# A change to a kernel

A Trainium2 kernel in Tile. Each change is traced through the code before it is run; then its result is given, and at the end why.

## The inputs

From the reference program:

~~~python
D_MODEL = 1024
BATCH = 1
SEQ = 1024
DEPTH = 2
CTX_LEN = 256
GRID_W = 64
N_EVEN = (DEPTH + 1) // 2
N_ODD = DEPTH // 2
NORM_EPS = 1e-6
F32 = jnp.float32
LRU_WIDTH = D_MODEL
LRU_HEADS = 8
LRU_HEAD_DIM = LRU_WIDTH // LRU_HEADS
LRU_CONV = 4
LRU_C = 8.0
S5_WIDTH = D_MODEL // 2
S5_GROUP = 16
S5_GROUPS = S5_WIDTH // S5_GROUP
S5_STATE = 64
S5_DT_MIN = 1e-3
S5_DT_MAX = 1e-1
EVEN_SPLITS = (LRU_WIDTH, 2 * LRU_WIDTH, 2 * LRU_WIDTH + S5_WIDTH)
EVEN_IN = 2 * LRU_WIDTH + 2 * S5_WIDTH
EVEN_MIX = LRU_WIDTH + S5_WIDTH
MLA_HEADS = 8
MLA_Q_RANK = 384
MLA_KV_RANK = 256
MLA_NOPE = 128
MLA_ROPE = 64
MLA_V = 128
MLA_WIDTH = MLA_HEADS * MLA_V
MLA_SPLITS = (MLA_Q_RANK, MLA_Q_RANK + MLA_KV_RANK, MLA_Q_RANK + MLA_KV_RANK + MLA_ROPE)
MLA_IN = MLA_Q_RANK + MLA_KV_RANK + MLA_ROPE + MLA_WIDTH
MLA_SCALE = 1.0 / math.sqrt(MLA_NOPE + MLA_ROPE)
ROPE_AXIS = MLA_ROPE // 2
ROPE_BASE = 10000.0
Q_BLOCK = 128
kernel_name = 'hybrid_rglru_s5_mla_prefix_dit'
~~~

The reference program's inputs, by name, type and shape:

~~~text
x: float32 [1, 1024, 1024]
c: float32 [1, 1024]
ctx: float32 [1, 256, 1024]
c_ctx: float32 [1024]
norm_g: float32 [2, 1024]
mod_w: float32 [2, 1024, 3072]
mod_b: float32 [2, 3072]
ev_w_in: float32 [1, 1024, 3072]
lru_conv_w: float32 [1, 4, 1024]
lru_conv_b: float32 [1, 1024]
lru_wr: float32 [1, 2, 8, 128, 128]
lru_br: float32 [1, 2, 1024]
lru_wi: float32 [1, 2, 8, 128, 128]
lru_bi: float32 [1, 2, 1024]
lru_lam: float32 [1, 2, 1024]
s5_lam_re: float32 [1, 2, 32, 64]
s5_lam_im: float32 [1, 2, 32, 64]
s5_log_dt: float32 [1, 2, 32, 64]
s5_b_re: float32 [1, 2, 32, 64, 16]
s5_b_im: float32 [1, 2, 32, 64, 16]
s5_c_re: float32 [1, 2, 32, 16, 64]
s5_c_im: float32 [1, 2, 32, 16, 64]
s5_d: float32 [1, 32, 16]
s5_glu_w: float32 [1, 512, 512]
s5_glu_b: float32 [1, 512]
ev_w_out: float32 [1, 1536, 1024]
mla_w_in: float32 [1, 1024, 1728]
mla_q_norm: float32 [1, 384]
mla_w_uq: float32 [1, 384, 1536]
mla_kv_norm: float32 [1, 256]
mla_w_ukv: float32 [1, 256, 2048]
mla_w_out: float32 [1, 1024, 1024]
final_g: float32 [1024]
~~~

## The kernel

This version passes the check below. Parts that the changes do not touch are left out, as marked.

~~~python
import math
from contextlib import ExitStack
import numpy as np
import concourse.bass as bass
import concourse.tile as tile
from concourse import mybir
F32 = mybir.dt.float32
F32R = mybir.dt.float32r
AF = mybir.ActivationFunctionType
ALU = mybir.AluOpType
PSUM = bass.MemoryType.PSUM
DRAM = bass.MemoryType.DRAM
NCTX, NLAT, NT = 256, 1024, 1280
BLK = ((0, 256), (256, 512), (768, 512))
SEG = ((0, 256, 1), (256, 1024, 0))
CH, NCH = 8, 160
EXT = NCH + 32
MAGIC = 1.5 * 2.0 ** 23
TWO_PI = float(np.float32(6.283185))
ONE_PI = TWO_PI / 2
INV_2PI = 1.0 / (2.0 * math.pi)
C1 = 6.28125
C2 = float(np.float32(np.round((2 * math.pi - C1) * 2 ** 21) / 2 ** 21))
C3 = 2 * math.pi - C1 - C2
EPS = 1e-6
SCALE = 1.0 / math.sqrt(192.0)
def shape_constants():
    ident = np.eye(128, dtype=np.float32)
    d = np.repeat(np.arange(2), 64)[:, None]
    j = 7 - np.arange(8)[None, :]
# ... lines 31 to 39 left out
    dmask[:, 0] = np.eye(16)
    inv = np.float32(10000.0) ** (-np.arange(0, 32, 2, dtype=np.float32) / np.float32(32))
    t = np.arange(NLAT)
    row = (t // 64).astype(np.float32)[:, None] * inv
    col = (t % 64).astype(np.float32)[:, None] * inv
    cosr, sinr = [], []
    for a in (row, col):
        cosr += [np.cos(a).T, np.cos(a).T]
        sinr += [-np.sin(a).T, np.sin(a).T]
    cosr, sinr = np.concatenate(cosr, 0), np.concatenate(sinr, 0)
    rope = np.stack([np.concatenate([cosr, cosr], 0), np.concatenate([sinr, sinr], 0)], 1)
    return {
        "ident": ident, "sel": np.tile(np.eye(32, 2, dtype=np.float32), (4, 1)), "kpow": kpow, "tau": tau,
        "dmask": dmask.reshape(128, 16), "rope": rope.astype(np.float32),
    }
N1_ORDER = (6, 0, 1, 2, 3, 4, 5, 7)
ROPE_ORDER = np.concatenate([np.arange(0, 16), np.arange(32, 48), np.arange(16, 32), np.arange(48, 64)])
def lay_out(x, c, ctx, c_ctx, norm_g, mod_w, mod_b, ev_w_in, lru_conv_w, lru_conv_b, lru_wr, lru_br,
            lru_wi, lru_bi, lru_lam, s5_lam_re, s5_lam_im, s5_log_dt, s5_b_re, s5_b_im, s5_c_re, s5_c_im,
            s5_d, s5_glu_w, s5_glu_b, ev_w_out, mla_w_in, mla_q_norm, mla_w_uq, mla_kv_norm, mla_w_ukv,
            mla_w_out, final_g):
    def chan(a):
        return a.reshape(*a.shape[:-1], -1, 128)
    def wtiles(w, n=128):
        k, m = w.shape
        return w.reshape(k // 128, 128, m // n, n).transpose(2, 1, 0, 3)
    def states(a):
        return a[0].transpose(0, 2, 1).reshape(128, 32)
    out = {}
    out["xT"] = np.concatenate([ctx[0], x[0]], 0).T.reshape(8, 128, NT)
    out["cT"] = np.stack([c[0], c_ctx], 0).reshape(2, 8, 128).transpose(2, 1, 0)
    out["mod_w"] = mod_w
    out["mod_b"] = mod_b.reshape(2, 3, 8, 128).transpose(3, 0, 1, 2)
    out["gains"] = np.concatenate([
        norm_g.reshape(2, 8, 128).transpose(2, 0, 1).reshape(128, 16), final_g.reshape(8, 128).T,
        mla_q_norm[0].reshape(3, 128).T, mla_kv_norm[0].reshape(2, 128).T,
        s5_glu_b[0].reshape(4, 128).T], 1)
    out["w_in"] = wtiles(ev_w_in[0])
    out["lru"] = np.concatenate([
        lru_conv_w[0].reshape(4, 8, 128).transpose(2, 1, 0),
        lru_conv_b[0].reshape(8, 128).T[:, :, None],
        lru_lam[0].reshape(2, 8, 128).transpose(2, 1, 0),
        np.stack([lru_br[0], lru_bi[0]], 1).reshape(4, 8, 128).transpose(2, 1, 0)], 2)
    out["gate_w"] = np.stack([lru_wr[0], lru_wi[0]], 1).reshape(4, 8, 128, 128).transpose(1, 2, 0, 3)
    out["s5p"] = np.stack([states(s5_lam_re), states(s5_lam_im), states(s5_log_dt)], 1)
    out["s5bc"] = np.stack(
        [a[0].transpose(0, 2, 1, 3).reshape(128, 32, 16) for a in (s5_b_re, s5_b_im)]
        + [a[0].transpose(0, 3, 1, 2).reshape(128, 32, 16) for a in (s5_c_re, s5_c_im)], 1)
    dd = s5_d[0].reshape(8, 4, 16).transpose(1, 2, 0)
    out["s5d"] = np.stack([dd, dd], 1).reshape(128, 8)
    out["glu_w"] = wtiles(s5_glu_w[0])
    out["w_out"] = wtiles(ev_w_out[0])
    wi = mla_w_in[0]
    kr = wi[:, 640:704][:, ROPE_ORDER]
    out["mla_in"] = wtiles(np.concatenate([kr, kr, wi[:, 384:640], wi[:, :384], wi[:, 704:]], 1))
    uq = mla_w_uq[0].reshape(384, 8, 192)
    out["w_uq"] = wtiles(np.concatenate(
        [uq[:, :, :128].reshape(384, 1024), uq[:, :, 128:][:, :, ROPE_ORDER].reshape(384, 512)], 1))
    ukv = mla_w_ukv[0].reshape(256, 8, 256)
    out["w_uk"] = wtiles(ukv[:, :, :128].reshape(256, 1024))
    out["w_uv"] = wtiles(ukv[:, :, 128:].reshape(256, 1024), 256)
    out["w_o"] = wtiles(mla_w_out[0])
    out.update(shape_constants())
    return {k: np.ascontiguousarray(v) for k, v in out.items()}
class Kernel:
    def __init__(self, ctx, tc, t):
        self.tc, self.nc, self.t = tc, tc.nc, t
        self.const = ctx.enter_context(tc.tile_pool(name="const", bufs=1))
        self.dram = ctx.enter_context(tc.tile_pool(name="dram", bufs=1, space=DRAM))
        self.n = 0
        self.last = self.extra = None
        self.vk = "s5"
    def pool(self, name, side="left"):
        return self.tc.alloc_tile_pool(name=name, bufs=1, side=side, reuse_waits="tile")
    def tl(self, pool, shape, tag, bufs, dtype=F32):
        self.n += 1
        return pool.tile(shape, dtype, name=f"{tag}_{self.n}", tag=tag, bufs=bufs)
    def big(self, shape=(128, NT), dtype=F32, name="b"):
        self.n += 1
        return self.slots.tile(list(shape), dtype, name=f"{name}_{self.n}", tag="big", bufs=11)
    def far(self, shape=(128, NT), dtype=F32, name="f"):
        self.n += 1
        return self.rslots.tile(list(shape), dtype, name=f"{name}_{self.n}", tag="far", bufs=16)
    def more(self, shape=(128, NT), dtype=F32, name="m"):
        if self.extra is None:
            return self.big(shape, dtype, name)
        self.n += 1
        return self.extra.tile(list(shape), dtype, name=f"{name}_{self.n}", tag="more", bufs=7)
    def qslot(self, shape, dtype=F32, name="q"):
        self.n += 1
        return self.rslots.tile(list(shape), dtype, name=f"{name}_{self.n}", tag="q", bufs=9)
    def bslot(self, shape=(128, NT), dtype=F32, name="s"):
        self.n += 1
        return self.bp.tile(list(shape), dtype, name=f"{name}_{self.n}", tag="b", bufs=8)
    def bank(self, shape, tag, bufs):
        n = math.prod(shape[1:])
        p = self.tl(self.ps, [128, 512], tag, bufs)[:, 0:n]
        if len(shape) == 2:
            return p
        names = "abc"[:len(shape) - 1]
        return p.rearrange(f"p ({' '.join(names)}) -> p {' '.join(names)}", **dict(zip(names, shape[1:])))
    def split(self, raw, pool, tag, bufs, shape):
        nc = self.nc
        self.n += 1
        hi = pool.tile(shape, F32R, name=f"{tag}_hi_{self.n}", tag=tag + "h", bufs=bufs)
        nc.scalar.copy(hi, raw)
        lo = pool.tile(shape, F32R, name=f"{tag}_lo_{self.n}", tag=tag + "l", bufs=bufs)
        nc.vector.tensor_sub(lo, raw, hi.bitcast(F32))
        return hi, lo
    def weights(self, src, k, n=128):
        nc = self.nc
        self.n += 1
        raw = self.wp.tile([128, k, n], F32, name=f"wraw_{self.n}", tag="wraw", bufs=1)
        nc.sync.dma_start(raw, src)
        return self.split(raw, self.wp, "w", 2, [128, k, n])
    def mm3(self, out, w, x, start, stop):
        mm = self.nc.tensor.matmul
        mm(out, w[0], x[0], start=start, stop=False)
        mm(out, w[0], x[1], start=False, stop=False)
        mm(out, w[1], x[0], start=False, stop=stop)
    def table(self, *a, **k):
        if self.last is None:
            self.last = self.nc.scalar.activation(*a, **k)
        else:
            with self.tc.issue_after(self.last.ins):
                self.last = self.nc.scalar.activation(*a, **k)
    def load_const(self):
        nc, t = self.nc, self.t
        def ld(name):
            a = self.const.tile(list(t[name].shape), F32, name=f"c_{name}", tag=f"c_{name}")
            nc.sync.dma_start(a, t[name])
            return a
        self.cT = ld("cT")
# ... lines 173 to 178 left out
        self.ones = c.tile([128, 128], F32, name="ones")
        nc.vector.memset(self.ones, 1.0)
        self.eps = c.tile([128, 1], F32, name="eps")
        nc.vector.memset(self.eps, EPS)
        self.half_pi = c.tile([128, 1], F32, name="half_pi")
        nc.vector.memset(self.half_pi, math.pi / 2)
        self.cs = c.tile([128, 8, 32], F32, name="cs")
        nc.vector.memset(self.cs, 0.0)
        nc.scalar.activation(self.cs[:, :, 0:2], self.cT, AF.Silu)
        self.gneg = c.tile([128, 29], F32, name="gneg")
        nc.vector.tensor_scalar(self.gneg, self.gains[:, 0:29], -1.0, None, ALU.mult)
        self.mod = {}
        for layer, part in ((0, 0), (0, 1), (0, 2), (1, 0), (1, 1), (1, 2)):
            self.mod[layer, part] = c.tile([128, 2, 8], F32, name=f"mod{layer}{part}")
    def mod_load(self, runs, alloc):
        nc, t = self.nc, self.t
        tiles = []
        for j in range(4):
            m = alloc([128, 2, 512], name="mw")
            c0 = 0
            for layer, part, k0, nk in runs:
                a = part * 1024 + 128 * k0
                nc.sync.dma_start(m[:, :, c0:c0 + 128 * nk],
                                  t["mod_w"][layer, 256 * j:256 * j + 256, a:a + 128 * nk].rearrange("(a p) c -> p a c", a=2))
                c0 += 128 * nk
            tiles.append(m)
        return tiles
    def mod_unit(self, runs, tiles, alloc, tag="s5", bufs=2):
        nc = self.nc
        pm = self.bank([128, 512], tag, bufs)
        for kt in range(8):
            g = 32 * (kt % 4)
            nc.tensor.matmul(pm[g:g + 32, :], self.cs[:, kt, :], tiles[kt // 2][:, kt % 2], start=(kt < 4), stop=(kt >= 4))
        row = alloc([128, 512], name="mrow")
        nc.vector.tensor_copy(row, pm)
        pt = self.bank([128, 4, 2], tag, bufs)
        for cc in range(4):
            nc.tensor.matmul(pt[:, cc], row[:, 128 * cc:128 * cc + 128], self.sel, start=True, stop=True)
        c0 = 0
        for layer, part, k0, nk in runs:
            for i in range(2):
                nc.vector.tensor_add(self.mod[layer, part][:, i, k0:k0 + nk], pt[:, c0:c0 + nk, i],
                                     self.mod_b[:, layer, part, k0:k0 + nk])
            c0 += nk
    def norm_scale(self, layer, k0, nk):
        sc = self.mod[layer, 1]
        g = self.gneg[:, 8 * layer + k0:8 * layer + k0 + nk]
        for i in range(2):
            self.nc.vector.scalar_tensor_tensor(sc[:, i, k0:k0 + nk], sc[:, i, k0:k0 + nk], 1.0, g, ALU.add, ALU.mult)
    def neg_rstd(self, banks, r, n):
        nc = self.nc
        for ps, s, z in banks:
            nc.scalar.activation(r[:, s:s + z], ps, AF.Ln, bias=self.eps, scale=1.0 / n)
        for ps, s, z in banks:
            e = r[:, s:s + z]
            t = self.row((128, z))
            nc.scalar.activation(e, e, AF.Exp, scale=-0.5)
            nc.scalar.activation(t, e, AF.Square, scale=math.sqrt(0.5 / n))
            nc.vector.scalar_tensor_tensor(t, ps, n * EPS, t, ALU.add, ALU.mult)
            nc.vector.scalar_tensor_tensor(e, t, -1.5, e, ALU.add, ALU.mult)
        return r
    def column_sums(self, acc, n=NT, tag="g", bufs=3):
        blocks = BLK if n == NT else [(s, min(512, n - s)) for s in range(0, n, 512)]
        banks = []
        for s, z in blocks:
            p = self.bank([128, z], tag, bufs)
            self.nc.tensor.matmul(p, self.ones, acc[:, s:s + z], start=True, stop=True)
            banks.append((p, s, z))
        return banks
    def s5_small(self):
        nc, t, c, sp = self.nc, self.t, self.const, self.sp
        tt, ts, stt = nc.vector.tensor_tensor, nc.vector.tensor_scalar, nc.vector.scalar_tensor_tensor
        LR, LI, LD = self.s5p[:, 0], self.s5p[:, 1], self.s5p[:, 2]
        sm = sp.tile([128, 12, 32], F32, name="s5small")
        dt, lr, th, n_, u, den, nr, fr, fi, x1, x2 = (sm[:, i] for i in range(11))
        self.s5_rho = c.tile([128, 32], F32, name="s5rho")
        self.s5_u8 = c.tile([128, 32], F32, name="s5u8")
# ... lines 256 to 264 left out
        NP = 19
        v = sp.tile([128, 32, NP], F32, name="s5v", tag="vx", bufs=4)
        w = sp.tile([128, 32, NP], F32, name="s5w", tag="vx", bufs=4)
        bc = lambda a, k: a.unsqueeze(2).to_broadcast([128, 32, k])
        kpow = sp.tile([128, 2, NP], F32, name="s5k")
# ... lines 270 to 275 left out
        sn = sp.tile([128, 32, NP], F32, name="s5sin")
        hs = sp.tile([128, 32, NP], F32, name="s5half")
# ... lines 278 to 301 left out
        ccp = sp.tile([128, 2, 32, 16], F32, name="s5c")
        nc.sync.dma_start(ccp, t["s5bc"][:, 2:4])
        bb = sp.tile([128, 2, 33, 16], F32, name="s5bb")
# ... lines 305 to 316 left out
    def s5_weights(self, Pre, Pim, bb, ccp):
        nc, sp = self.nc, self.sp
        tt, stt = nc.vector.tensor_tensor, nc.vector.scalar_tensor_tensor
        scr = self.s5scr = self.dram.tile([16, 128, 4, 2, 128], F32, name="s5scr")
        seq = self.s5seq = self.dram.tile([32, 16, 256], F32, name="s5seq")
        Kt = sp.tile([128, 8, 144], F32, name="s5K")
# ... lines 323 to 325 left out
        for Q in range(8):
# ... lines 327 to 364 left out
            for g4 in range(4):
                g = 4 * Q + g4
                o = pk[32 * g4:32 * g4 + 32]
                for k in range(2):
                    C = Cs[k][:, g4].rearrange("p m h -> p (m h)")
# ... lines 370 to 385 left out
        for kt in range(8):
# ... lines 387 to 393 left out
        for kt in range(1, 8):
# ... lines 395 to 415 left out
    def row(self, shape=(128, 512), name="row"):
        return self.tl(self.rp, list(shape), "row", 2)
    def w_in(self, nts, evacs):
        ws = [self.weights(self.t["w_in"][nt], 8) for nt in nts]
        ps = [[self.bank([128, z], tag, 3) for _, z in BLK] for tag, _ in zip(("mm", "g"), nts)]
        def part(w, p, b, kt):
            s, z = BLK[b]
            self.mm3(p[b], (w[0][:, kt], w[1][:, kt]), tuple(a[:, s:s + z] for a in self.n0[kt]), kt == 0, kt == 7)
# ... lines 424 to 432 left out
        for evac, p in zip(evacs, ps):
            for b, (s, z) in enumerate(BLK):
                evac(p[b], s, z)
    def chunks_in(self, nts, outs):
        nc = self.nc
        evacs, tiles = [], []
        for _ in nts:
            o = self.big([128, CH, NCH], name="chunks")
            def evac(p, s, z, o=o):
                nc.scalar.copy(o[:, ::-1, s // CH:(s + z) // CH], p.rearrange("p (c j) -> p j c", j=CH))
            evacs.append(evac)
            tiles.append(o)
        self.w_in(nts, evacs)
        for o, d in zip(tiles, outs):
            nc.gpsimd.dma_start(d, o)
    def fill(self, n=1):
        for _ in range(n):
            if self.fillers:
                self.raw_in(*self.fillers.pop(0))
    def raw_in(self, nt, out):
        nc = self.nc
        self.w_in((nt,), (self.raw_evac(out),))
    def raw_evac(self, out):
        def evac(p, s, z):
            o = self.row((128, z))
            self.nc.scalar.copy(o, p)
            self.nc.sync.dma_start(out[:, s:s + z], o)
        return evac
    def lru_prep(self):
# ... lines 462 to 479 left out
        self.lru_s = self.const.tile([128, 2, 8, 2], F32, name="lrus")
# ... lines 481 to 487 left out
        def evac(p, s, z):
            nc.scalar.copy(x[:, s:s + z], p)
            nc.scalar.activation(u[:, s:s + z], p, AF.Identity, bias=cw(4), scale=cw(2))
        self.w_in((h,), (evac,))
        stt = nc.vector.scalar_tensor_tensor
        for s, z, _ in SEG:
# ... lines 494 to 497 left out
    def head_mix(self, h, u, us):
# ... lines 499 to 537 left out
        nc.gpsimd.dma_start(self.mixdr[h], hs[0])
    def s5t(self, shape, tag, bufs=1):
        return self.tl(self.sp, shape, tag, bufs)
    def s5_tables(self, b):
# ... lines 542 to 556 left out
    def s5_batch(self, b, cos, sn):
# ... lines 558 to 564 left out
        U = self.s5t([128, 2, NCH], "U", 2)
# ... lines 566 to 570 left out
        H = self.s5t([128, 4 * EXT + 2], "H")
# ... lines 572 to 587 left out
        Hv = H[:, 1:1 + 4 * EXT].rearrange("p (k g c) -> p k g c", k=2, g=2)
        nc.gpsimd.memset(Hv[0:64, :, :, 0:1], 0.0)
        nc.gpsimd.memset(Hv[64:128, :, :, EXT - 1:EXT], 0.0)
        nc.gpsimd.tensor_copy(Hv[64:128, :, :, 0:32], Hv[64:128, :, :, NCH:EXT])
        Hn = Hv[:, :, :, 0:NCH]
        tt(t2, sn[:, ::-1], Hn[:, ::-1], ALU.mult)
        R = S
# ... lines 595 to 597 left out
        for g in range(2):
            nc.tensor.matmul(p[:, g], w[:, 4, g], U[:, g], start=True, stop=False)
            nc.tensor.matmul(p[:, g], w[:, 2, g], R[:, 0, g], start=False, stop=False)
            nc.tensor.matmul(p[:, g], w[:, 3, g], R[:, 1, g], start=False, stop=True)
        y = self.s5t([128, 2, NCH], "y")
        nc.scalar.copy(y, p)
        for g in range(2):
            c0 = (2 * b + g) * 16
            nc.sync.dma_start(self.ydr[c0:c0 + 16].rearrange("h j c -> j h c"), y[:, g])
    def s5_act(self):
        nc = self.nc
        self.ys = ys = []
        for i in range(4):
            y = self.big(name="yg")
            nc.sync.dma_start(y, self.ydr[128 * i:128 * i + 128].rearrange("p j c -> p (j c)"))
            nc.scalar.activation(y, y, AF.Gelu_apprx_tanh)
            ys.append((y, *self.split_big(y, alloc=self.bslot if i < 3 else self.big)))
    def s5_glu(self):
        nc = self.nc
        by_chunk = lambda a: a.rearrange("p (c j) -> p j c", j=CH)
        ys, gbs = self.ys, []
        for i in range(4):
            gb = self.big(name="gb")
            nc.sync.dma_start(gb, self.gbdr[128 * i:128 * i + 128])
            nc.scalar.activation(gb, gb, AF.Silu)
            gbs.append(by_chunk(gb))
        for i in range(4):
            w = self.weights(self.t["glu_w"][i], 4)
            g = self.big(name="glu")
            for s, z in BLK:
                p = self.bank([128, z], "g", 3)
                for kt in range(4):
                    self.mm3(p, (w[0][:, kt], w[1][:, kt]), (ys[kt][1][:, s:s + z], ys[kt][2][:, s:s + z]), kt == 0, kt == 3)
                nc.scalar.activation(g[:, s:s + z], p, AF.Sigmoid, bias=self.gains[:, 29 + i:30 + i])
            nc.vector.tensor_mul(g, g, ys[i][0])
            nc.vector.tensor_mul(gbs[i], g.rearrange("p (j c) -> p j c", j=CH), gbs[i])
            self.mix[8 + i] = self.split_big(gbs[i].rearrange("p j c -> p c j").rearrange("p c j -> p (c j)"), alloc=self.bslot if i < 3 else self.big)
    def mix_a(self, h):
        nc = self.nc
        m, g = self.big(name="mixa"), self.big(name="ga")
        nc.sync.dma_start(m, self.mixdr[h])
        nc.sync.dma_start(g, self.gadr[h])
        nc.scalar.activation(g, g, AF.Silu)
        nc.vector.tensor_mul(m, m, g)
        self.mix[h] = self.split_big(m, alloc=self.far)
    def split_big(self, m, width=NT, alloc=None):
        nc, alloc = self.nc, alloc or self.big
        hi = alloc([128, width], F32R, name="hi")
        nc.scalar.copy(hi, m)
        lo = alloc([128, width], F32R, name="lo")
        nc.vector.tensor_sub(lo, m, hi.bitcast(F32))
        return hi, lo
    def layer0(self):
        nc, tc = self.nc, self.tc
        dr = lambda name, shape: self.dram.tile(shape, F32, name=name)
        self.udr, self.ydr = (dr(n, [512, CH, NCH]) for n in ("udr", "ydr"))
        self.gbdr = dr("gbdr", [512, NT])
        self.mixdr, self.gadr, self.x1dr = (dr(n, [8, 128, NT]) for n in ("mixdr", "gadr", "x1dr"))
        self.rp = self.pool("rows")
        self.slots = self.pool("L")
        self.wp = self.pool("wp", "right")
        self.rslots = self.pool("n0", "right")
        self.norm0()
        self.gp = self.pool("gw")
        self.sp = self.pool("setup")
        urows = lambda d, i: d[128 * i:128 * i + 128]
        gbs = [(20 + i, urows(self.gbdr, i)) for i in range(4)]
# ... lines 665 to 672 left out
        for h in range(8):
# ... lines 674 to 679 left out
            if h < 3:
                for _ in range(2 if h else 4):
                    next(step)
            if h == 2:
                self.sp.release()
                self.sp = self.pool("sp")
                self.chunks_in((18, 19), [urows(self.udr, i) for i in (2, 3)])
                tabs = [self.s5_tables(b) for b in range(2)]
            if h > 2:
                for b in range(3 * h - 9, 3 * h - 6):
                    self.s5_batch(b, *tabs[b])
                    if b < 14:
                        tabs.append(self.s5_tables(b + 2))
                self.fill()
        self.fill()
        self.s5_batch(15, *tabs[15])
        self.sp.release()
        self.gp.release()
        self.bp = self.pool("B")
        self.s5_act()
        self.fill(len(self.fillers) - 2)
        last = [self.fillers.pop(0) for _ in range(2)]
        evs = [self.raw_evac(o) for _, o in last]
        self.w_in([nt for nt, _ in last], evs)
        for h in range(8):
            self.mix_a(h)
        self.s5_glu()
        self.out0()
    def out0(self):
        nc = self.nc
        runs = [((1, part, 4 * u, 4),) for part in (1, 0, 2) for u in range(2)]
        gt = self.mod[0, 2]
        acc = self.bslot([128, NT], name="acc1")
        for dt in range(8):
            ws = [self.weights(self.t["w_out"][dt, :, 6 * i:6 * i + 6], 6) for i in range(2)]
            xr = self.big([128, NT], name="xr")
            nc.sync.dma_start(xr, self.t["xT"][dt])
            ps = [self.bank([128, z], "g" if dt % 2 else "mm", 3) for _, z in BLK]
            for n, w in enumerate(ws):
                for p, (s, z) in zip(ps, BLK):
                    for k in range(6):
                        x = self.mix[6 * n + k]
                        self.mm3(p, (w[0][:, k], w[1][:, k]), tuple(a[:, s:s + z] for a in x), n + k == 0, n * k == 5)
            for p, (s, z), i in zip(ps, BLK, (1, 0, 0)):
                nc.vector.scalar_tensor_tensor(xr[:, s:s + z], p, gt[:, i, dt:dt + 1], xr[:, s:s + z], ALU.mult, ALU.add)
            if dt < 7:
                nc.gpsimd.dma_start(self.x1dr[dt], xr)
            else:
                nc.gpsimd.dma_start(self.x1dr[dt], xr)
                self.x17 = xr
            if dt == 0:
                nc.scalar.activation(acc, xr, AF.Square)
            else:
                sq = self.big([128, NT], name="sq1")
                nc.scalar.activation(sq, xr, AF.Square)
                nc.vector.tensor_add(acc, acc, sq)
            if dt < 6:
                self.mod_unit(runs[dt], self.mod_load(runs[dt], self.big), self.row)
        self.norm_scale(1, 0, 8)
        self.sums1 = self.column_sums(acc)
    def norm1(self):
        nc = self.nc
        self.n1 = {}
        sh = self.mod[1, 0][:, ::-1]
        for dt in N1_ORDER:
            al = self.far if dt < 6 else self.big
            hi = al([128, NT + 2], F32R, name="n1hi")
            lo = al([128, NT + 2], F32R, name="n1lo")
            if dt == 7:
                x = self.x17
            else:
                x = self.big(name="n1x")
                nc.sync.dma_start(x, self.x1dr[dt])
            nc.scalar.copy(hi[:, 256:258], sh[:, :, dt])
            nc.vector.tensor_sub(lo[:, 256:258], sh[:, :, dt], hi.bitcast(F32)[:, 256:258])
            for s, z, i in ((0, 256, 1), (258, NLAT, 0)):
                e = slice(s, s + z)
                xs = x[:, 0:256] if i else x[:, 256:]
                sc = self.mod[1, 1][:, i, dt:dt + 1]
                nc.scalar.activation(hi[:, e], xs, AF.Copy, scale=sc)
                nc.vector.scalar_tensor_tensor(lo[:, e], xs, sc, hi.bitcast(F32)[:, e], ALU.mult, ALU.subtract)
            self.n1[dt] = hi, lo
    def proj1(self, nt, lat, spread=False, alloc=None):
        nc = self.nc
        w = self.weights(self.t["mla_in"][nt], 8)
        n = NLAT if lat else NT
        o = (alloc or self.big)([128, n], name="pr")
        bias = self.wp.tile([128, 2], F32, name=f"bias{nt}", tag="bias", bufs=4)
        off = NCTX if lat else 0
        if lat:
            blocks = [(256 + 342 * i, 342) for i in range(3)]
        else:
            blocks = [(0, 258), (258, 512), (770, 512)]
        ps = [self.bank([128, z], "mm", 3) for _, z in blocks]
        if spread:
            order = [(b, kt) for kt in N1_ORDER for b in range(3)]
        else:
            order = [(b, kt) for b in range(3) for kt in N1_ORDER]
        for b, kt in order:
            s, z = blocks[b]
            self.mm3(ps[b], (w[0][:, kt], w[1][:, kt]), tuple(a[:, s:s + z] for a in self.n1[kt]),
                     kt == N1_ORDER[0], kt == N1_ORDER[-1])
        for p, (s, z) in zip(ps, blocks):
            if s <= 256 < s + z:
                nc.vector.tensor_copy(bias, p[:, 256 - s:258 - s])
            for a, b in ((s, min(s + z, 256)), (max(s, 258), s + z)):
                if a < b:
                    t0 = a - (2 if a >= 258 else 0)
                    nc.vector.tensor_mul(o[:, t0 - off:t0 - off + b - a], p[:, a - s:b - s], self.rstd1[:, t0:t0 + b - a])
        return o, bias
    def low_rank(self, nts, lat):
        nc = self.nc
        n = NLAT if lat else NT
        segs = ((0, NLAT, 1),) if lat else ((0, NCTX, 0), (NCTX, NLAT, 1))
        os = []
        for m, nt in enumerate(nts):
            o, bias = self.proj1(nt, lat)
            for s, z, i in segs:
                nc.vector.tensor_scalar(o[:, s:s + z], o[:, s:s + z], bias[:, i:i + 1], None, ALU.add)
            os.append(o)
            if m == 0:
                acc = self.big([128, n], name="acc")
                nc.scalar.activation(acc, o, AF.Square)
            else:
                sq = self.big([128, n], name="sq")
                nc.scalar.activation(sq, o, AF.Square)
                nc.vector.tensor_add(acc, acc, sq)
        return os, self.column_sums(acc, n), n
    def normed(self, os, sums, n, g0, alloc):
        nc = self.nc
        r = self.neg_rstd(sums, self.big([128, n], name="rq"), 128 * len(os))
        res = []
        for m, o in enumerate(os):
            nc.vector.scalar_tensor_tensor(o, o, self.gneg[:, g0 + m:g0 + m + 1], r, ALU.mult, ALU.mult)
            res.append(self.split_big(o, n, alloc))
        return res
    def load_rope(self, alloc):
        self.rope_t = []
        for i in range(2):
            r = alloc([128, NLAT], name="rope")
            self.nc.sync.dma_start(r, self.t["rope"][:, i])
            self.rope_t.append(r)
    def rope(self, dst, src, s, alloc):
        nc = self.nc
        sw = alloc([128, NLAT], name="sw")
        nc.vector.stream_shuffle(sw, src[:, s:s + NLAT], [(i + 16) % 32 for i in range(32)])
        nc.vector.tensor_mul(sw, sw, self.rope_t[1])
        nc.vector.tensor_mul(dst[:, s:s + NLAT], src[:, s:s + NLAT], self.rope_t[0])
        nc.vector.tensor_add(dst[:, s:s + NLAT], dst[:, s:s + NLAT], sw)
    def layer1(self):
        nc = self.nc
        self.norm1()
        self.rstd1 = self.neg_rstd(self.sums1, self.bslot(name="rs1"), 1024)
        self.gdr = self.dram.tile([8, 128, NLAT], F32, name="gdr")
        kr, bias = self.proj1(0, False, True)
        kv = self.low_rank((1, 2), False)
        self.load_rope(self.big)
        for s, z, i in ((0, NCTX, 0), (NCTX, NLAT, 1)):
            nc.vector.tensor_scalar(kr[:, s:s + z], kr[:, s:s + z], bias[:, i:i + 1], None, ALU.add)
        self.rope(kr, kr, NCTX, self.big)
        self.kr = self.split_big(kr, alloc=self.bslot)
        self.gate1(0)
        self.ckv = self.normed(*kv, 27, self.bslot)
        for h in range(1, 8):
            self.gate1(h)
        q = self.low_rank((3, 4, 5), True)
        self.rslots.release()
        self.at1 = self.pool("at1", "right")
        self.rslots = self.pool("Q", "right")
        self.cq = self.normed(*q, 24, self.big)
        self.queries()
        self.rslots.release()
        self.at2 = self.pool("at2", "right")
    def gate1(self, h):
        g, bias = self.proj1(6 + h, True)
        self.nc.scalar.activation(g, g, AF.Silu, bias=bias[:, 1:2])
        self.nc.gpsimd.dma_start(self.gdr[h], g)
    def make_q(self, nt):
        w = self.weights(self.t["w_uq"][nt], 3)
        for s in (0, 512):
            p = self.bank([128, 512], "mm", 3)
            for kt in range(3):
                self.mm3(p, (w[0][:, kt], w[1][:, kt]), tuple(a[:, s:s + 512] for a in self.cq[kt]), kt == 0, kt == 2)
            yield slice(s, s + 512), p
    def queries(self):
        nc = self.nc
        self.qdr = self.dram.tile([8, 128, 2, NLAT], F32R, name="qdr")
        self.qrdr = self.dram.tile([8, 128, NLAT], F32R, name="qrdr")
        self.load_rope(self.qslot)
        self.vs = {0: [None] * 10}
        vfs = self.make_v(0, self.vs[0])
        self.k0, kfs = self.make_k(0)
        for pr in range(4):
            q = self.qslot([128, NLAT], name="qr")
            for e, p in self.make_q(8 + pr):
                nc.scalar.copy(q[:, e], p)
            self.rope(q, q, 0, self.qslot)
            hi, lo = self.split_big(q, NLAT, self.qslot)
            for r in range(2):
                d = self.qrdr[2 * pr + r]
                own, other = slice(64 * r, 64 * r + 64), slice(64 - 64 * r, 128 - 64 * r)
                nc.gpsimd.dma_start(d[own], hi[own])
                nc.gpsimd.dma_start(d[other], lo[own])
            for h in (2 * pr, 2 * pr + 1):
                qh, ql = self.qslot([128, NLAT], F32R, name="qh"), self.qslot([128, NLAT], F32R, name="ql")
                for e, p in self.make_q(h):
                    nc.scalar.copy(qh[:, e], p)
                    nc.vector.tensor_sub(ql[:, e], p, qh.bitcast(F32)[:, e])
                nc.gpsimd.dma_start(self.qdr[h, :, 0], qh)
                nc.gpsimd.dma_start(self.qdr[h, :, 1], ql)
            if pr == 0:
                for f in vfs + kfs:
                    f()
    def load_q(self, h):
        nc = self.nc
        q = []
        for i in range(2):
            q.append(self.tl(self.at2, [128, NLAT], "q", 4, F32R))
            nc.gpsimd.dma_start(q[i], self.qdr[h, :, i])
        qr = self.tl(self.at2, [128, NLAT], "qr", 2, F32R)
        nc.gpsimd.dma_start(qr, self.qrdr[h])
        sg = self.big([128, NLAT], name="sgl")
        nc.sync.dma_start(sg, self.gdr[h])
        return q, qr, sg
    def make_v(self, pr, res):
        nc = self.nc
        w = self.weights(self.t["w_uv"][pr], 2, 256)
        def piece(t):
            p = self.bank([128, 256], self.vk, 2)
            for kt in range(2):
                x = tuple(a[:, 128 * t:128 * t + 128] for a in self.ckv[kt])
                self.mm3(p, x, (w[0][:, kt], w[1][:, kt]), kt == 0, kt == 1)
            v = self.tl(self.at1, [128, 2, 256], "v", 20, F32R)
            nc.scalar.copy(v[:, 0], p)
            nc.vector.tensor_sub(v[:, 1], p, v.bitcast(F32)[:, 0])
            res[t] = (v[:, 0], v[:, 1])
        return [lambda t=t: piece(t) for t in range(10)]
    def make_k(self, h):
        nc = self.nc
        w = self.weights(self.t["w_uk"][h], 2)
        kh, kl = self.big(dtype=F32R, name="kh"), self.big(dtype=F32R, name="kl")
        def piece(s, z):
            p = self.bank([128, z], self.vk, 2)
            for kt in range(2):
                self.mm3(p, (w[0][:, kt], w[1][:, kt]), tuple(a[:, s:s + z] for a in self.ckv[kt]), kt == 0, kt == 1)
            nc.scalar.copy(kh[:, s:s + z], p)
            nc.vector.tensor_sub(kl[:, s:s + z], p, kh.bitcast(F32)[:, s:s + z])
        return (kh, kl), [lambda b=b: piece(*b) for b in BLK]
    def attention(self):
        nc = self.nc
        self.odr = self.dram.tile([8, 128, NLAT], F32, name="odr")
        self.vk = "pt"
        units = [(h, p) for h in range(8) for p in range(NLAT // 256)]
        st = {}
        mm = nc.tensor.matmul
        def products(u, e, d, s, z):
            h, p_ = u
            k, q, qr, _, _ = st[h]
            hb = 64 * (h % 2)
            c0 = 256 * p_ + 128 * e
            qs, ks = slice(c0, c0 + 128), slice(s, s + z)
            mm(d, q[0][:, qs], k[0][:, ks], start=True, stop=False)
            mm(d, q[0][:, qs], k[1][:, ks], start=False, stop=False)
            mm(d, q[1][:, qs], k[0][:, ks], start=False, stop=False)
            mm(d, qr[:, qs], self.kr[0][:, ks], start=False, stop=False)
            mm(d, qr[hb:hb + 64, qs], self.kr[1][hb:hb + 64, ks], start=False, stop=True)
        class Rows:
            def __init__(r, u, e):
                r.u, r.e = u, e
                r.sm = self.tl(self.at2, [128, 12], "sm", 6)
                r.S = [None] * 3
            def lat(r, n):
                r.S[n] = self.bank([128, 512], "S", 4)
                products(r.u, r.e, r.S[n], BLK[n][0], 512)
            def top(r, n):
                nc.vector.reduce_max(r.sm[:, n:n + 1], r.S[n], axis=mybir.AxisListType.X)
            def exps(r):
                sm = r.sm
                nc.vector.reduce_max(sm[:, 3:4], sm[:, 0:3], axis=mybir.AxisListType.X)
                nc.vector.tensor_scalar(sm[:, 4:5], sm[:, 3:4], -SCALE, None, ALU.mult)
                r.P = self.bslot(name="P") if r.e else self.big(name="P")
                for n, (s, z) in enumerate(BLK):
                    nc.scalar.activation(r.P[:, s:s + z], r.S[n], AF.Exp, bias=sm[:, 4:5], scale=SCALE,
                                         accum_out=sm[:, 5 + n:6 + n])
            def normalise(r):
                sm = r.sm
                nc.vector.reduce_sum(sm[:, 8:9], sm[:, 5:8], axis=mybir.AxisListType.X)
                nc.vector.reciprocal(sm[:, 9:10], sm[:, 8:9])
                nc.vector.tensor_scalar(r.P, r.P, sm[:, 9:10], None, ALU.mult)
        def ctx_scores(rows):
            c = self.bank([128, 2, 256], "Sc", 1)
            for r in rows:
                r.S[0] = c[:, r.e]
                products(r.u, r.e, r.S[0], 0, 256)
        class Flip:
            def __init__(f, rows, t2):
                f.t2 = t2
                f.pt = self.bank([128, 2, 2, 128], "pt", 2)
                for i in range(2):
                    for r in rows:
                        key = 128 * (2 * t2 + i)
                        nc.tensor.transpose(f.pt[:, i, r.e], r.P[:, key:key + 128], self.ident)
                f.ptv = f.pt.rearrange("p i e q -> p i (e q)")
                f.hi = self.tl(self.at2, [128, 2, 256], "ph", 3, F32R)
                f.lo = self.tl(self.at2, [128, 2, 256], "pl", 3, F32R)
                nc.scalar.copy(f.hi, f.ptv)
            def rest(f):
                nc.vector.tensor_sub(f.lo, f.ptv, f.hi.bitcast(F32))
        def weigh(u, pv, f):
            h = u[0]
            vv = [tuple(a[:, 128 * (h % 2):128 * (h % 2) + 128] for a in vs[h // 2][2 * f.t2 + i]) for i in range(2)]
            for i in range(2):
                mm(pv, vv[i][0], f.hi[:, i], start=(f.t2 + i == 0), stop=False)
                mm(pv, vv[i][1], f.hi[:, i], start=False, stop=False)
            for i in range(2):
                mm(pv, vv[i][0], f.lo[:, i], start=False, stop=(f.t2 == 4 and i == 1))
        def finish(u, pv):
            h, p_ = u
            _, _, _, sg, o = st[h]
            cs = slice(256 * p_, 256 * p_ + 256)
            nc.vector.tensor_mul(o[:, cs], pv, sg[:, cs])
            if p_ == 3:
                nc.gpsimd.dma_start(self.odr[h], o)
        with self.tc.manual_schedule():
            extra = []
            def fill(n=1):
                for _ in range(n):
                    if extra:
                        extra.pop(0)()
            vs = self.vs
            st[0] = (self.k0, *self.load_q(0), self.big([128, NLAT], name="oh"))
            prev = None
            for n in range(len(units) + 1):
                u = units[n] if n < len(units) else None
                if u and u[0] < 7:
                    h, nxt = u[0] + 1, u[0] // 2 + 1
                    if u[1] == 0:
                        nq = self.load_q(h)
                        nk, fs = self.make_k(h)
                        st[h] = (nk, *nq, self.big([128, NLAT], name="oh"))
                        if nxt < 4:
# ... lines 1021 to 1026 left out
                if u:
                    r0, r1 = Rows(u, 0), Rows(u, 1)
                    r0.lat(1)
                    r0.lat(2)
                    r0.top(1)
                if prev:
# ... lines 1033 to 1051 left out
                if u:
                    r1.lat(1)
                if prev:
                    weigh(pu, pv, f0)
# ... lines 1056 to 1060 left out
                if u:
                    r1.lat(2)
                if prev:
                    weigh(pu, pv, f1)
# ... lines 1065 to 1078 left out
                if prev:
                    def late_(pu=pu, pv=pv, x=f4):
                        weigh(pu, pv, x)
                        finish(pu, pv)
                    if not u:
                        late_()
                else:
                    late_ = None
                if u:
                    prev = (u, (r0, r1), late_)
        self.at2.release()
        self.at1.release()
    def out1(self):
        nc = self.nc
        self.rslots = self.pool("D", "right")
        os = []
        for h in range(8):
            o = self.big([128, NLAT], name="o")
            nc.sync.dma_start(o, self.odr[h])
            os.append(self.split_big(o, NLAT, self.far))
        xs = []
# ... lines 1100 to 1129 left out
def program(tc, t, upto=None):
    with ExitStack() as ctx:
        k = Kernel(ctx, tc, t)
        for phase in ((k.load_const, k.layer0, k.layer1), (k.attention,), (k.out1,)):
            with tc.tile_pool(name="ps", bufs=1, space=PSUM, reuse_waits="tile") as k.ps:
                for step in phase:
                    step()
def kernel(**inputs):
    import concourse.bacc as bacc
    from concourse.bass_utils import run_bass_kernel_spmd
    arrays = lay_out(**{k: np.asarray(v) for k, v in inputs.items()})
    nc = bacc.Bacc("TRN2", target_bir_lowering=False, num_devices=1)
    t = {k: nc.dram_tensor(f"in_{k}", a.shape, F32, kind="ExternalInput").ap() for k, a in arrays.items()}
    t["out"] = nc.dram_tensor("out_xT", (8, 128, NLAT), F32, kind="ExternalOutput").ap()
    with tile.TileContext(nc) as tc:
        program(tc, t)
    r = run_bass_kernel_spmd(nc, [{f"in_{k}": a for k, a in arrays.items()}], core_ids=[0])
    return np.ascontiguousarray(r.results[0]["out_xT"].reshape(1024, NLAT).T)[None]
~~~

## The check

Each version is built for the chip and then run in the instruction-level simulator with its race detector on. The run must end, and the outputs must be finite and agree with the reference within bounds. A version can fail by a data race, a semaphore race, a deadlock, NaN or inf, wrong values, a read of memory that it has not written, or a refusal by the build. The simulator fills memory that was never written with NaN and refuses most reads of bytes that still belong to an earlier tile. Tile gives a tile its slot at its first write; tiles of one tag take their slots in the order in which the code first writes them, while other ready work may be reordered; a deadlock over slots is found when the kernel is built.

## Change 1, to the kernel above

~~~diff
--- before.py
+++ after.py
@@ -52,7 +52,6 @@
         "ident": ident, "sel": np.tile(np.eye(32, 2, dtype=np.float32), (4, 1)), "kpow": kpow, "tau": tau,
         "dmask": dmask.reshape(128, 16), "rope": rope.astype(np.float32),
     }
-N1_ORDER = (6, 0, 1, 2, 3, 4, 5, 7)
 ROPE_ORDER = np.concatenate([np.arange(0, 16), np.arange(32, 48), np.arange(16, 32), np.arange(48, 64)])
 def lay_out(x, c, ctx, c_ctx, norm_g, mod_w, mod_b, ev_w_in, lru_conv_w, lru_conv_b, lru_wr, lru_br,
             lru_wi, lru_bi, lru_lam, s5_lam_re, s5_lam_im, s5_log_dt, s5_b_re, s5_b_im, s5_c_re, s5_c_im,
@@ -125,9 +124,6 @@
             return self.big(shape, dtype, name)
         self.n += 1
         return self.extra.tile(list(shape), dtype, name=f"{name}_{self.n}", tag="more", bufs=7)
-    def qslot(self, shape, dtype=F32, name="q"):
-        self.n += 1
-        return self.rslots.tile(list(shape), dtype, name=f"{name}_{self.n}", tag="q", bufs=9)
     def bslot(self, shape=(128, NT), dtype=F32, name="s"):
         self.n += 1
         return self.bp.tile(list(shape), dtype, name=f"{name}_{self.n}", tag="b", bufs=8)
@@ -722,11 +718,8 @@
                         self.mm3(p, (w[0][:, k], w[1][:, k]), tuple(a[:, s:s + z] for a in x), n + k == 0, n * k == 5)
             for p, (s, z), i in zip(ps, BLK, (1, 0, 0)):
                 nc.vector.scalar_tensor_tensor(xr[:, s:s + z], p, gt[:, i, dt:dt + 1], xr[:, s:s + z], ALU.mult, ALU.add)
-            if dt < 7:
-                nc.gpsimd.dma_start(self.x1dr[dt], xr)
-            else:
-                nc.gpsimd.dma_start(self.x1dr[dt], xr)
-                self.x17 = xr
+            nc.gpsimd.dma_start(self.x1dr[dt], xr)
+            self.x17 = xr
             if dt == 0:
                 nc.scalar.activation(acc, xr, AF.Square)
             else:
@@ -741,7 +734,7 @@
         nc = self.nc
         self.n1 = {}
         sh = self.mod[1, 0][:, ::-1]
-        for dt in N1_ORDER:
+        for dt in range(8):
             al = self.far if dt < 6 else self.big
             hi = al([128, NT + 2], F32R, name="n1hi")
             lo = al([128, NT + 2], F32R, name="n1lo")
@@ -749,7 +742,7 @@
                 x = self.x17
             else:
                 x = self.big(name="n1x")
-                nc.sync.dma_start(x, self.x1dr[dt])
+                nc.gpsimd.dma_start(x, self.x1dr[dt])
             nc.scalar.copy(hi[:, 256:258], sh[:, :, dt])
             nc.vector.tensor_sub(lo[:, 256:258], sh[:, :, dt], hi.bitcast(F32)[:, 256:258])
             for s, z, i in ((0, 256, 1), (258, NLAT, 0)):
@@ -772,13 +765,13 @@
             blocks = [(0, 258), (258, 512), (770, 512)]
         ps = [self.bank([128, z], "mm", 3) for _, z in blocks]
         if spread:
-            order = [(b, kt) for kt in N1_ORDER for b in range(3)]
+            order = [(b, kt) for kt in range(8) for b in range(3)]
         else:
-            order = [(b, kt) for b in range(3) for kt in N1_ORDER]
+            order = [(b, kt) for b in range(3) for kt in range(8)]
         for b, kt in order:
             s, z = blocks[b]
             self.mm3(ps[b], (w[0][:, kt], w[1][:, kt]), tuple(a[:, s:s + z] for a in self.n1[kt]),
-                     kt == N1_ORDER[0], kt == N1_ORDER[-1])
+                     kt == 0, kt == 7)
         for p, (s, z) in zip(ps, blocks):
             if s <= 256 < s + z:
                 nc.vector.tensor_copy(bias, p[:, 256 - s:258 - s])
@@ -787,13 +780,13 @@
                     t0 = a - (2 if a >= 258 else 0)
                     nc.vector.tensor_mul(o[:, t0 - off:t0 - off + b - a], p[:, a - s:b - s], self.rstd1[:, t0:t0 + b - a])
         return o, bias
-    def low_rank(self, nts, lat):
+    def low_rank(self, nts, lat, alloc=None):
         nc = self.nc
         n = NLAT if lat else NT
         segs = ((0, NLAT, 1),) if lat else ((0, NCTX, 0), (NCTX, NLAT, 1))
         os = []
         for m, nt in enumerate(nts):
-            o, bias = self.proj1(nt, lat)
+            o, bias = self.proj1(nt, lat, alloc=alloc)
             for s, z, i in segs:
                 nc.vector.tensor_scalar(o[:, s:s + z], o[:, s:s + z], bias[:, i:i + 1], None, ALU.add)
             os.append(o)
@@ -840,16 +833,16 @@
         self.kr = self.split_big(kr, alloc=self.bslot)
         self.gate1(0)
         self.ckv = self.normed(*kv, 27, self.bslot)
-        for h in range(1, 8):
+        for h in range(1, 6):
             self.gate1(h)
-        q = self.low_rank((3, 4, 5), True)
+        q = self.low_rank((3, 4, 5), True, self.far)
+        self.gate1(6)
+        self.cq = self.normed(*q, 24, self.big)
+        self.gate1(7)
         self.rslots.release()
         self.at1 = self.pool("at1", "right")
-        self.rslots = self.pool("Q", "right")
-        self.cq = self.normed(*q, 24, self.big)
+        self.at2 = self.pool("at2", "right")
         self.queries()
-        self.rslots.release()
-        self.at2 = self.pool("at2", "right")
     def gate1(self, h):
         g, bias = self.proj1(6 + h, True)
         self.nc.scalar.activation(g, g, AF.Silu, bias=bias[:, 1:2])
@@ -863,41 +856,41 @@
             yield slice(s, s + 512), p
     def queries(self):
         nc = self.nc
-        self.qdr = self.dram.tile([8, 128, 2, NLAT], F32R, name="qdr")
-        self.qrdr = self.dram.tile([8, 128, NLAT], F32R, name="qrdr")
-        self.load_rope(self.qslot)
+        self.qdr = self.dram.tile([8, 128, NLAT], F32, name="qdr")
+        self.qrdr = self.dram.tile([4, 128, NLAT], F32, name="qrdr")
+        self.load_rope(self.big)
         self.vs = {0: [None] * 10}
         vfs = self.make_v(0, self.vs[0])
-        self.k0, kfs = self.make_k(0)
+        self.k0, kfs = self.make_k(0, self.bslot)
         for pr in range(4):
-            q = self.qslot([128, NLAT], name="qr")
+            q = self.big([128, NLAT], name="qr")
             for e, p in self.make_q(8 + pr):
                 nc.scalar.copy(q[:, e], p)
-            self.rope(q, q, 0, self.qslot)
-            hi, lo = self.split_big(q, NLAT, self.qslot)
-            for r in range(2):
-                d = self.qrdr[2 * pr + r]
-                own, other = slice(64 * r, 64 * r + 64), slice(64 - 64 * r, 128 - 64 * r)
-                nc.gpsimd.dma_start(d[own], hi[own])
-                nc.gpsimd.dma_start(d[other], lo[own])
+            self.rope(q, q, 0, self.big)
+            nc.gpsimd.dma_start(self.qrdr[pr], q)
             for h in (2 * pr, 2 * pr + 1):
-                qh, ql = self.qslot([128, NLAT], F32R, name="qh"), self.qslot([128, NLAT], F32R, name="ql")
+                q = self.big([128, NLAT], name="qn") if h % 2 else self.qraw()
                 for e, p in self.make_q(h):
-                    nc.scalar.copy(qh[:, e], p)
-                    nc.vector.tensor_sub(ql[:, e], p, qh.bitcast(F32)[:, e])
-                nc.gpsimd.dma_start(self.qdr[h, :, 0], qh)
-                nc.gpsimd.dma_start(self.qdr[h, :, 1], ql)
+                    nc.scalar.copy(q[:, e], p)
+                nc.gpsimd.dma_start(self.qdr[h], q)
             if pr == 0:
                 for f in vfs + kfs:
                     f()
+    def qraw(self):
+        return self.tl(self.at2, [128, NLAT], "qraw", 1)
     def load_q(self, h):
         nc = self.nc
-        q = []
-        for i in range(2):
-            q.append(self.tl(self.at2, [128, NLAT], "q", 4, F32R))
-            nc.gpsimd.dma_start(q[i], self.qdr[h, :, i])
+        raw = self.qraw()
+        nc.sync.dma_start(raw, self.qdr[h])
+        q = self.split(raw, self.at2, "q", 2, [128, NLAT])
+        raw = self.qraw()
+        own = slice(64 * (h % 2), 64 * (h % 2) + 64)
+        other = slice(64 - own.start, 128 - own.start)
+        for e in (own, other):
+            nc.sync.dma_start(raw[e], self.qrdr[h // 2, own])
         qr = self.tl(self.at2, [128, NLAT], "qr", 2, F32R)
-        nc.gpsimd.dma_start(qr, self.qrdr[h])
+        nc.scalar.copy(qr, raw)
+        nc.vector.tensor_sub(qr[other], raw[other], qr.bitcast(F32)[other])
         sg = self.big([128, NLAT], name="sgl")
         nc.sync.dma_start(sg, self.gdr[h])
         return q, qr, sg
@@ -914,10 +907,10 @@
             nc.vector.tensor_sub(v[:, 1], p, v.bitcast(F32)[:, 0])
             res[t] = (v[:, 0], v[:, 1])
         return [lambda t=t: piece(t) for t in range(10)]
-    def make_k(self, h):
+    def make_k(self, h, alloc=None):
         nc = self.nc
         w = self.weights(self.t["w_uk"][h], 2)
-        kh, kl = self.big(dtype=F32R, name="kh"), self.big(dtype=F32R, name="kl")
+        kh, kl = ((alloc or self.big)(dtype=F32R, name=n) for n in ("kh", "kl"))
         def piece(s, z):
             p = self.bank([128, z], self.vk, 2)
             for kt in range(2):
~~~

### Trace

1. The diff, in order.
 - `N1_ORDER` goes. `norm1` and both orders in `proj1` use `range(8)`, with start at `kt == 0` and stop at `kt == 7`.
 - `qslot` (tag "q", 9 slots in `rslots`) goes.
 - `out0`: `x1dr[dt]` is written for every dt, and `self.x17 = xr` is set each trip.
 - `norm1`: the `x1dr` reload moves from the sync queue to the gpsimd queue.
 - `low_rank` takes `alloc`. The q projections go to tag "far".
 - `layer1`: `gate1(6)` and `gate1(7)` move around `normed(*q, 24, self.big)`. Pool Q goes, and `at2` opens before `queries`.
 - `queries`: `qdr` is [8,128,1024] F32 and `qrdr` is [4,128,1024] F32. Tiles use `big` and the new `qraw` (tag "qraw", 1 slot in `at2`). `make_k(0, self.bslot)` puts k0 in tag "b".
 - `load_q`: loads raw fp32 and splits on chip, with new tags "qh" and "ql" of 2 slots each.
 - `make_k`: takes `alloc`.

2. Does the new kt order break an accumulation group? Spread order is kt = 0 with b = 0,1,2, then kt = 1, up to kt = 7. Each b has its own "mm" bank. The first product in a bank is kt 0 with `start`, and the last is kt 7 with `stop`. The Trainium skill says that the first matmul of a group clears the bank's written-bits and later ones add. One group per bank keeps this right.

3. Is `x17` the proper tile? Assignments for dt 0 to 6 are overwritten, and after the loop it is the dt = 7 `xr`. `norm1` reads it at `dt == 7`, and the other trips read `x1dr[0..6]`. Writer and reader are both tracked on the DRAM tile, and Tile orders them by semaphore.

4. Slots "big" in `norm1`. At dt 6 and 7 four tiles persist (n1hi and n1lo twice), along with `x17` and one or two `n1x`. That is at most 7 of 11. Tag "far" holds 12 tiles for dt 0 to 5. The 16 `mix` tiles were last read by `out0`, earlier in program order, so they free without needing `norm1`.

5. Slots "far" with the q outputs: 12 plus three `pr` tiles gives 15 of 16. `normed` rewrites each `o` in place, and `rslots.release()` follows `gate1(7)`, after the last reads of both kinds.

6. Slots "big" around `normed(*q...)`. n1[6] and n1[7] keep 4, because `gate1(7)` still reads them. `rq` is 1 and the six hi/lo tiles are 6: exactly 11. The sums `acc` and `sq`, and the g of `gate1(6)`, end with earlier work. Then `gate1(7)` wants one more. `rq` is last read by the m = 2 `scalar_tensor_tensor`, which waits for nothing later, so its slot frees and the step proceeds.

7. Slots "big" in `queries`: `cq` 6 and `rope_t` 2 make 8. `qr`, `sw` and `qn` come one after another, each with a short life ended by a DMA or a vector op. At most 11 are needed at once, and each wait is on earlier work.

8. Values through `load_q`. For h = 3, `own` is 64:128 and `other` is 0:64. `qrdr[1, 64:128]` is loaded into both halves of `raw`, so all 128 partitions are written. `scalar.copy(qr, raw)` rounds all, then `qr[other]` becomes raw minus the rounded part. In `products`, `qr` against `kr[0]`, whose halves repeat the same key, gives hi·hi plus lo·hi. The own half against `kr[1]` gives hi·lo. The same three terms appear. The vector inputs `raw[other]` and `qr[other]` start in the same quadrant. `qdr[h]` is written by `queries` for all h before any load. Closed as to values.

9. Tag "qraw", one slot: writes are h = 0, 2, 4, 6 in `queries`, then two per `load_q`. Each use ends with a DMA out, or with the copy and subtraction just after it in the code. The second `raw` of a `load_q` waits for the split of the first, which does not depend on the second.

10. Space on the right. The old far pool is 16 × 5152 (5128 padded to a multiple of 32) = 82,432 bytes per partition. Now `at1` has v: 20 × 2048 = 40,960. `at2` has qh 8,192, ql 8,192, qr 8,192, ph 6,144, pl 6,144, sm 6 × 48 = 288 (384 if padded to 64 each), and qraw 4,096: 41,248 to 41,344. Together that is 82,208 to 82,304, no growth over the far pool. The constant pool's size is partly left out, so the total cannot be formed. The known pools (big 56,672, rows 4,096, wp about 20,480, B about 41,000) leave several KiB for it under the roughly 208 KiB that the Trainium skill calls usable. No refusal follows from these lines.

11. Slots "b", 8 of them (`tag="b", bufs=8`), through `layer1`. `acc1` is read last by `column_sums`, and its slot frees. `rstd1` takes 1. `self.kr = self.split_big(kr, alloc=self.bslot)` takes 2. `normed(*kv, 27, self.bslot)` has two tensors, hi and lo: 4. That makes 7 with `rstd1`. `make_k(0, self.bslot)` adds kh (the 8th) and kl, which takes `rstd1`'s slot after its last read in `gate1(7)`. So `queries` itself goes through, and ends with 2 + 4 + 2 = 8 slots held.

12. Who wants a ninth? `exps` in `attention` has `r.P = self.bslot(name="P") if r.e else self.big(name="P")`. For unit (0, 0) the second `Rows`, e = 1, first writes its P into tag "b". Which of the eight is free by then?
 - `kr`: read by `products` for every unit up to (7, 3). Not free.
 - `ckv`: read by `make_k` for every later head and by `make_v` for pairs 1 to 3. `u[0] < 7` with `h = u[0] + 1` goes up to make_k(7), called at unit (6, 0). Not free.
 - k0: `st[0] = (self.k0, ...)`, read by `products` for units (0, 0) to (0, 3), that is n = 0 to 3. Not free before n = 3.
 The old code put k0 in "big", which left two "b" slots for the e = 1 P of the units. The new code leaves none.

13. Can k0's release come first? It needs the scores of unit (0, 3). In trip n = 1 `prev` is unit (0, 0): `Flip` transposes `r.P` of both rows, and `weigh` consumes them on TensorE. The block is under `manual_schedule`, and matmuls keep program order, as the Trainium skill states for TensorE. Unit (0, 3)'s products stand in trip 3, behind the transposes of trip 1, which need the e = 1 P of unit (0, 0), which needs a slot that k0 holds. That is a closed ring. The "S" banks tie it as well: with 4 slots, later latent scores need `exps` of earlier rows, and the e = 1 `exps` cannot write.

14. Could left-out lines break the ring? Part of `attention` is left out, including the calls of `exps` and `Flip`. Wherever those calls stand, P of unit (0, 0) must be written before its own flips, which `prev` places in trip 1. No printed line releases or reopens pool B between `make_k(0, self.bslot)` and `exps`.

15. Weighing. The projection order, the DRAM layouts, the far and big slots and the query values all close. The space on the right is unproven as a fault. The one failure is certain on every schedule: nine live tiles for eight slots of tag "b", with the release behind the request. The forecast is a slot deadlock, found while the kernel is built, before any value is computed.

Verdict before the run: it deadlocks (chance of passing: 5 in 100).

### Result

The version deadlocked.

~~~text
DeadlockException: Deadlock detected!
Tile qraw_1341_9060 (needed by I-9061, InstDMACopy from kernel.py::890) is waiting for a slot of tag 'qraw' of pool 'at2' (bufs=1); all of that tag's slots are held by qraw_1339_9054.
Tile P_1251_8575 (needed by I-8576, InstActivation from kernel.py::955) is waiting for a slot of tag 'b' of pool 'B' (bufs=8); all of that tag's slots are held by hi_1039_6878, hi_1051_6991, hi_1053_6996, kh_1135_7952, kl_1136_7953, lo_1040_6880, lo_1052_6993, lo_1054_6998.
Tile Sc_1258_8616 (needed by I-8617, InstMatmult from kernel.py::934) is waiting for a slot of tag 'Sc' of pool 'ps' (bufs=1); all of that tag's slots are held by Sc_1247_8537.
If the tiles on a line above must be live at the same time, raise bufs= for their tag or give some of them another tag.
  line 1137, in kernel: with tile.TileContext(nc) as tc:
~~~

## Trying a fix

Step 12 found it: P_1251 waits for tag "b"; hi_1039/lo_1040 are `kr`, hi_1051 to lo_1054 are `ckv`, kh_1135/kl_1136 are k0. The qraw and Sc lines follow behind. Head 0's e = 1 P needs slots elsewhere; "big" has the two that k0 vacated.

~~~diff
--- before.py
+++ after.py
@@ -951,5 +951,5 @@
                 nc.vector.reduce_max(sm[:, 3:4], sm[:, 0:3], axis=mybir.AxisListType.X)
                 nc.vector.tensor_scalar(sm[:, 4:5], sm[:, 3:4], -SCALE, None, ALU.mult)
-                r.P = self.bslot(name="P") if r.e else self.big(name="P")
+                r.P = self.bslot(name="P") if r.e and r.u[0] else self.big(name="P")
                 for n, (s, z) in enumerate(BLK):
                     nc.scalar.activation(r.P[:, s:s + z], r.S[n], AF.Exp, bias=sm[:, 4:5], scale=SCALE,
~~~

Units of head 0 take both P from "big"; from unit (1, 0) on, k0's two "b" slots are free. The tightest point is trip 4: two `sgl` of heads 0 and 1, the new one, `oh` of head 0, two k pairs and three P make exactly 11. Both P of unit (0, 3) likely end in that trip. Left-out call positions remain the risk. Chance of passing: 80 in 100.

The patched version passed the check.

The run bears out the cause: with head 0's e = 1 P in "big", the build ends and the values agree. The patched version was not run on a chip. The patch cures the fault and keeps the whole change; it gives up two "big" slots' slack during head 0. The count of 11 in trip 4, and that the qraw line "follow[s] behind", rest partly on left-out lines; the pass shows only that neither blocks.

## Why change 1 failed

A slot can be given again only when its tile's last use has run, so where every release stands behind a request, the tag needs a slot for each tile then alive and one more for the tile requested. The rule comes from the check's account of slots, with `bufs=8` in `bslot` and the message. Before the change `make_k` used `self.big`, which left two 'b' slots for P.

On a chip. The build stops while the instructions are being ordered, so no program exists and nothing reaches a chip.

The trace in hindsight. Steps 11 and 12 decided it, and both hold. Recounted, step 10's 82,208 to 82,304 bytes hold too. Step 13's order of flips against later products rests partly on left-out lines, as step 14 admits; the 'S' banks, and the 'Sc' bank of the message, tie the ring on printed lines. The other places raised (q layout, 'far' and 'big' counts, 'qraw', space on the right) pass unaltered in the patched version, which differs only in where head 0's e = 1 P goes.

To carry over. When a change moves a long-lived tile to another pool tag, count that tag's live tiles at each later request made while the tile lives, and ask whether the release that would free a slot stands behind that request.
